# A change to a kernel

A Trainium2 kernel in Tile. Each change is traced through the code before it is run; then its result is given, and at the end why.

## The inputs

From the reference program:

~~~python
D_MODEL = 1024
BATCH = 1
SEQ = 1024
DEPTH = 2
DEC_BATCH = 8
DEC_SEQ = 4
PAST_LEN = 8192
PAGE_SIZE = 128
N_MIXERS = 2
N_A = (DEPTH + 1) // 2
N_B = DEPTH // 2
W_LRU = 1536
N_BLK = 16
BLK_W = W_LRU // N_BLK
CONV_W = 4
LRU_C = 8.0
EXPAND = 128
H_B = D_MODEL // EXPAND
DK_B = EXPAND
DV_B = D_MODEL // H_B
INNER_B = H_B * DK_B
CHUNK = 64
EPS = 1e-6
kernel_name = "hawk_hgrn2_hybrid_step"
_drawn_inputs = setup_inputs
def setup_inputs(seed: int = 0) -> dict:
    key = jax.random.key(seed)
    ks = jax.random.split(key, 24)
    nrm = jax.random.normal
    f32 = jnp.float32
    a_sig = jax.random.uniform(ks[12], (N_A, W_LRU), f32, 0.9, 0.999)
    return {
        "x_prompt": nrm(ks[0], (BATCH, SEQ, D_MODEL), f32),
        "x_sample": nrm(ks[1], (DEC_BATCH, DEC_SEQ, D_MODEL), f32),
        "state_lru_h": 0.5 * nrm(ks[2], (N_A, DEC_BATCH, W_LRU), f32),
        "state_lru_conv": nrm(ks[3], (N_A, DEC_BATCH, CONV_W - 1, W_LRU), f32),
        "state_hgrn": 0.5 * nrm(ks[4], (N_B, DEC_BATCH, H_B, DK_B, DV_B), f32),
        "norm_gain": 1.0 + 0.1 * nrm(ks[5], (DEPTH, D_MODEL), f32),
        "a_w_in": nrm(ks[6], (N_A, D_MODEL, 2 * W_LRU), f32) * D_MODEL ** -0.5,
        "a_conv_w": nrm(ks[7], (N_A, CONV_W, W_LRU), f32) * CONV_W ** -0.5,
        "a_conv_b": 0.01 * nrm(ks[8], (N_A, W_LRU), f32),
        "a_w_r": nrm(ks[9], (N_A, N_BLK, BLK_W, BLK_W), f32) * BLK_W ** -0.5,
        "a_b_r": 0.01 * nrm(ks[10], (N_A, W_LRU), f32),
        "a_w_i": nrm(ks[11], (N_A, N_BLK, BLK_W, BLK_W), f32) * BLK_W ** -0.5,
        "a_b_i": 0.01 * nrm(ks[13], (N_A, W_LRU), f32),
        "a_lambda": jnp.log(a_sig) - jnp.log1p(-a_sig),
        "a_w_out": nrm(ks[14], (N_A, W_LRU, D_MODEL), f32) * W_LRU ** -0.5,
        "b_w_in": nrm(ks[15], (N_B, D_MODEL, 4 * INNER_B), f32) * D_MODEL ** -0.5,
        "b_lb_logits": nrm(ks[16], (DEPTH, INNER_B), f32),
        "b_o_gain": 1.0 + 0.1 * nrm(ks[17], (N_B, INNER_B), f32),
        "b_w_out": nrm(ks[18], (N_B, INNER_B, D_MODEL), f32) * INNER_B ** -0.5,
        "final_gain": 1.0 + 0.1 * nrm(ks[19], (D_MODEL,), f32),
    }
def setup_inputs(seed=0):
    import zlib
    import numpy as np
    out = dict(_drawn_inputs(seed))
    spreads = {}
    factors = {'a_b_r': 24.584, 'a_b_i': 8.0}
    for name, (base, spread) in spreads.items():
        noise = np.random.default_rng([zlib.crc32(name.encode()), seed]).standard_normal(out[name].shape)
        drawn = base * np.exp(spread * noise) if base else spread * noise
        out[name] = __import__('jax').numpy.asarray(drawn.astype(out[name].dtype))
    for name, factor in factors.items():
        out[name] = (out[name] * factor).astype(out[name].dtype)
    return out
~~~

## The kernel

This version passes the check below. Parts that the changes do not touch are left out, as marked.

~~~python
from contextlib import ExitStack
from itertools import chain, cycle, islice
from random import Random
import numpy as np
import concourse.bacc as bacc
import concourse.bass as bass
import concourse.tile as tile
from concourse import mybir
from concourse._compat import with_exitstack
from concourse.bass_utils import run_bass_kernel_spmd
from concourse.masks import make_identity
F32 = mybir.dt.float32
# ... lines 13 to 18 left out
KB = 5
# ... lines 20 to 33 left out
SEQ = 1024
NB = 8
NS = 4
TOK = SEQ + NB * NS
CH = 352
NCH = 3
WL = 1536
KD = D // 128
ML = WL // 128
H = 8
EPS = 1e-6
HT, QT = TOK // 2, TOK // 4
Y2 = 10
class Flow:
# ... lines 48 to 85 left out
        self.sets.append(next((self.SETS[o] for o in emit.__code__.co_names if o in self.SETS), 0) if eng == "ACT" else 0)
# ... lines 87 to 91 left out
    def plan(self, key, stop=None):
# ... lines 93 to 97 left out
        dma = locked = taken = 0.0
# ... lines 99 to 103 left out
        for _ in range(n):
# ... lines 105 to 124 left out
            if kb:
                dma = max(dma, t0 + 2.6) + kb / 250.0
# ... lines 127 to 163 left out
    def search(self, best, tries, first):
        rng = Random(1)
        key, late = list(best[1]), [i for i in best[3] if self.ops[i][0] == "PE" and best[1][i] > first + 20.0][0]
        end = best[2][late]
        for _ in range(tries):
# ... lines 169 to 174 left out
            if got[2][late] <= end:
                end = got[2][late]
                for i in got[3]:
                    key[i] = got[1][i]
        return min(best, self.plan(key), key=lambda g: g[0])
    def run(self, tries=0, first=0.0):
        self.after = [[] for _ in self.ops]
        for i, o in enumerate(self.ops):
            for d in o[3]:
                self.after[d].append(i)
        best = got = self.plan([o[4] for o in self.ops])
        for _ in range(self.TURNS):
            got = self.plan(self.back(got[2], got[4]))
            self.ends.append(got[0])
            best = min(best, got, key=lambda g: g[0])
        if tries:
            best = self.search(best, tries, first)
        self.log = [(i, self.ops[i][0], best[1][i], best[2][i]) for i in best[3]]
        for i in best[3]:
            self.ops[i][2]()
# ... lines 195 to 202 left out
def tile_trunk(ctx: ExitStack, tc: tile.TileContext, xT, prm, hc, w0, wg, wo0, w1, wo1, s_in,
               yT, h_out, c_out, sp_out, ss_out):
    nc = tc.nc
    V, S, G, T, Q = nc.vector, nc.scalar, nc.gpsimd, nc.tensor, nc.sync
    const = ctx.enter_context(tc.tile_pool(name="const", bufs=1))
# ... lines 208 to 214 left out
    R = work.tile([128, 4, TOK], F32, tag="R", name="R")
    P = const.tile([128, NPRM], F32, name="prm_sb")
# ... lines 217 to 223 left out
    def mm3(out, w, xh, xl, first, last):
        wh, wl = w
        T.matmul(out, wh, xh, start=first, stop=False)
        T.matmul(out, wh, xl, start=False, stop=False)
        T.matmul(out, wl, xh, start=False, stop=last)
    def run(*gens):
        for g in gens:
            for _ in g:
                pass
    ident = const.tile([128, 128], F32, name="ident")
    make_identity(nc, ident)
    ones = const.tile([128, 128], F32, name="ones")
    V.memset(ones, 1.0)
    mhalf = const.tile([128, 9], F32, name="mhalf")
    V.memset(mhalf, -0.5)
    sm = const.tile([128, 12 * 16], F32, name="smalls")
    smn = [0]
    epsc = const.tile([128, 1], F32, name="eps")
# ... lines 242 to 246 left out
    x1a = [nc.dram_tensor(f"x1a_{m}", (128, TOK), F32, kind="Internal").ap() for m in range(KD)]
    xnd = [nc.dram_tensor(f"xn_{m}", (128, TOK), F32, kind="Internal").ap() for m in range(KD)]
    x1d = [nc.dram_tensor(f"x1_{m}", (128, TOK), F32, kind="Internal").ap() for m in range(KD)]
    KR = chunks.tile([128, KB * CH], F32, tag="k", bufs=1, name="k")
    def spans(n):
        return [(a, min(128, n - a)) for a in range(0, n, 128)]
    def norm_sum(sums, acc, n, start, stop):
        for s, (a, u) in zip(sums, spans(n)):
            T.matmul(s[:u], acc[:, a:a + u], ones[:, :1], start=start, stop=stop)
# ... lines 256 to 259 left out
            b = acts.tile([128, TOK], F32R, tag="P", name="xl")
            hs.append(a)
            ls.append(b)
        return hs, ls
# ... lines 264 to 270 stand in the diff
        pl = l0.enter_context(tc.tile_pool(name="l0", bufs=1, reuse_waits="tile"))
        fl = Flow("PE")
        def fixed(name, shape, dt=F32, pool=None):
            return (pool or pl).tile(shape, dt, tag=name, name=name)
# ... lines 275 to 278 left out
        def dma(dst, src, r=(), w=(), prio=5, kb=180, q=Q, us=0.45):
            fl.add("SP" if q is Q else "ACT", us, lambda: q.dma_start(dst, src), r, w, prio, kb * (1.0 if r else 0.75))
        def act(n, emit, r, w, prio=5, more=0.0):
            fl.add("ACT", 0.08 + 0.00086 * n + more, emit, r, w, prio)
        def dve(n, emit, r, w, prio=5, both=False):
            own = 0.13 if "scalar_tensor_tensor" in emit.__code__.co_names else 0.075
            fl.add("DVE", own + 0.00104 * n, emit, r, w, prio, both=both)
        def pool(n, emit, r, w, prio=5):
            fl.add("POOL", 0.15 + 0.0022 * n, emit, r, w, prio)
        def subtract(e, n, b, x, a, r, w, prio):
            emit = lambda: e.tensor_tensor(b, x, a.bitcast(F32), op=ALU.subtract)
            if e is G:
# ... lines 291 to 296 left out
        td = fixed("td", [96, 2, CH])
        gh = fixed("gh", [128, 6, 128], F32R)
        gl = fixed("gl", [128, 6, 128], F32R)
        gs = fixed("gs", [96, 2, 96])
        t0 = fixed("t0", [128, 3, NB])
# ... lines 302 to 304 left out
        nrs = cycle([(fixed(f"nr{i}", [128, 4]), ("nr", i)) for i in range(2)])
# ... lines 306 to 308 left out
        ks = [(KR[:, chunk(i)], ("k", i)) for i in range(KB)]
        ts, xrs = cycle(ks[:3]), cycle(ks[3:])
        xos = ring("xo", NXO)
        hct = fixed("hct", [128, ML * NB * 4])
        cs = hct[:, ML * NB:].rearrange("p (m b j) -> p m b j", m=ML, b=NB)
        h0 = hct[:, :ML * NB].rearrange("p (m b) -> p m b", m=ML)
        cst = fixed("cst", [128, ML, 9, 3])
        hst = fixed("hst", [128, ML, 9])
        tails = fixed("tails", [128, 12])
        X = fixed("X", [128, 6 * TOK], F32R)
        ST = C("ST")
        rows = [C("sg") for _ in range(6)]
        slots = [(r[:, chunk(c)], ("sg", i, c)) for i, r in enumerate(rows) for c in range(NCH)]
        halves = slots[:9], slots[9:]
        sgr = cycle(slots)
        YH = [fixed(f"yh{j}", [128, TOK], F32R) for j in range(3)]
        YL = [fixed(f"yl{j}", [128, TOK], F32R) for j in range(3)]
# ... lines 326 to 329 left out
        def weights(src, n, prio=2, e=G, at=None, q=Q, own=()):
            own = iter(own)
            got = []
            for a in range(0, n, 512):
                m = min(512, n - a)
                raw, *rk = next(own, None) or next(raws)
                if at:
                    (hi, hk), (lo, lk) = ((o[:, a:a + m], k) for o, k in at)
                else:
                    (hi, hk), (lo, lk) = next(his), next(los)
                dma(raw[:, :m], src[:, a:a + m], (), rk, prio, m / 2, q)
                act(m, lambda hi=hi, raw=raw, m=m: S.copy(hi[:, :m], raw[:, :m]), rk, (hk,), prio)
                subtract(e, m, lo[:, :m], raw[:, :m], hi[:, :m], (*rk, hk), (lk,), prio)
# ... lines 343 to 348 left out
        def product(w, xs, step=8, more=()):
            ps, pk = next(mm)
            n = len(xs)
            for s in range(0, n, step):
                ks = range(s, min(n, s + step))
                def emit(ks=ks):
                    for k in ks:
                        mm3(ps[:, :CH], w(k)[:2], *xs[k][:2], k == 0, k == n - 1)
                fl.add("PE", 0.484 * len(ks), emit, (*(q for k in ks for q in (*xs[k][2], *w(k)[2])), *more), (pk,), 1, main=True)
# ... lines 358 to 382 left out
        def norm(acc, own=None, sums=None, sumk=()):
# ... lines 384 to 398 left out
            bc, bk = next(hg)
            fl.add("PE", 0.7, lambda: T.matmul(bc[:, :CH], ones, dg[:, :CH], start=True, stop=True), (dk,), (bk,), 0)
            return bc[:, :CH], bk
        def scaled_parts(c, k, x, xk, bc, bk, g, gk, e, prio=1):
# ... lines 403 to 472 left out
        def lru(g):
# ... lines 474 to 484 left out
            for c in range(NCH):
                s = c % 2
                R = R2[s]
                ab = a_rows[s].rearrange("p (j n) -> p j n", j=3)
# ... lines 489 to 574 left out
        def out_last(src):
            blocks = [{} for _ in range(KD)]
# ... lines 577 to 612 left out
            for c in range(NCH):
# ... lines 614 to 623 left out
                bc, bk = norm(acc)
# ... lines 625 to 627 left out
        def first1(i, c):
# ... lines 629 to 632 left out
            if i == 0:
                o, ok = pairs[1][:, 0, q], [("R", 1, 0, c)]
                act(CH, lambda: S.activation(o, ps[:, :CH], AF.Silu), (pk,), ok, 0)
            else:
                t, tk = next(ts)
                act(CH, lambda: S.activation(t, ps[:, :CH], AF.Tanh, scale=0.5), (pk,), (tk,), 0)
                for o, a, b, ks in ((ST, lc, lbc, [("ST", j, c) for j in range(3)]), (a_rows[0], lcn, lc, [("a", 0, c)])):
                    pool(0.3 * CH, lambda o=o, a=a, b=b: G.tensor_scalar(o[:, q], t, a[:, :1], b[:, :1], op0=ALU.mult, op1=ALU.add),
                         (tk, ("sm1",)), ks, 0)
        ws1 = {}
        warm, wk = next(hg)
        for _ in range(WARM):
            fl.add("PE", 0.25, lambda: T.matmul(warm[:, :128], ones, ones, start=True, stop=True), (), (wk,), 9)
        g0 = fixed("g0", [128, 8])
        dma(g0, prm[:, PRM["g0"][0]:PRM["g0"][1]], (), (("g0",),), 0, 4, S)
        dma(P, prm, (), (("P",),), 0, 74, S)
        def seq(keys, prio, *emits):
            for eng, emit in emits:
                fl.add(eng, 0.09, emit, (("P",),), keys, prio, both=eng == "DVE")
        def smalls():
            def v(f, *a, **k):
                seq((("sm",),), 0.5, ("DVE", lambda: f(*a, **k)))
            def ttv(o, a, b, op):
                v(V.tensor_tensor, o, a, b, op=op)
            def other(emit, key="sm"):
                seq(((key,),), 0.5, ("ACT", emit))
# ... lines 659 to 662 left out
            for j in range(3):
                w = slice(32 * j, 32 * j + 32)
                other(lambda w=w, j=j: S.copy(hbd[w].rearrange("p (i g) -> p i g", i=2), hb[w].rearrange("p (i g j) -> p i g j", i=2, j=3)[:, :, :, j]), "smb")
# ... lines 666 to 680 left out
        def smalls1():
            def v(f, *a, **k):
                seq((("sm1",),), 6, ("DVE", lambda: f(*a, **k)))
# ... lines 684 to 688 left out
            ttv(e0, pv("l0"), mx, ALU.subtract)
            ttv(e1, pv("l1"), mx, ALU.subtract)
# ... lines 691 to 697 left out
            ttv(lb, e1, e0, ALU.subtract)
# ... lines 699 to 701 left out
        def masks():
            def v(f, *a, **k):
                seq((ks[3][1], ks[4][1], ("masks",)), 6, ("DVE", lambda: f(*a, **k)))
            def ttv(o, a, b, op):
                v(V.tensor_tensor, o, a, b, op=op)
            def iota(o, pattern, base, step):
                seq((ks[3][1], ks[4][1], ("masks",)), 6, ("POOL", lambda: G.iota(o, pattern=pattern, base=base, channel_multiplier=step)))
            mi = ks[3][0].bitcast(I32)
            ri, ci = mi[:, :32], mi[:, 32:64]
            lt, xf, mt, m2 = (ks[4][0][:, 32 * i:32 * i + 32] for i in range(4))
# ... lines 712 to 716 left out
            v(V.tensor_copy, xf, ri)
            for key, lo, hi in ((1, 1, 2), (2, 2, 4), (4, 4, 8), (8, 8, 32)):
                v(V.tensor_scalar, mt, xf, float(lo), None, op0=ALU.is_ge)
                ttv(mt, mt, lt, ALU.mult)
                v(V.tensor_scalar, m2, xf, float(hi), None, op0=ALU.is_lt)
# ... lines 722 to 728 stand in the diff
            v(V.tensor_scalar, bi, bi, 31, None, op0=ALU.bitwise_and)
            v(V.tensor_copy, bf, bi)
            iota(bi, [[4, NB]], 0, 0)
            v(V.tensor_copy, bt, bi)
            ttv(bf, bf, bt, ALU.subtract)
# ... lines 734 to 739 left out
        homes += [[(o[:, :1024], ("wy", i, o is YH[i])) for o in (YH[i], YL[i])] for i in range(3)]
        later = [(), (), [("X", b) for b in range(12, 18)]]
        later += [[(n, i, c) for n in ("yh", "yl") for c in range(NCH)] for i in range(3)]
# ... lines 743 to 752 left out
        def begin(c, first, last):
            for i in range(first, last):
                ws.append(weights(items[i][0], 1024, (0, 1, 1.2, 1.6, 1.7, 1.8)[i], V if i in VI else G, homes[i], Q if i else S, raw1[i]))
            for k, (x, xk) in enumerate(raw[c]):
                dma(x, xT[k][:, chunk(c)], (), (xk,), (0, 1.4, 1.9)[c])
                if c == 0:
                    a, b = xh[k][:, chunk(0)], xl[k][:, chunk(0)]
                    act(CH, lambda x=x, a=a, k=k: S.activation(a, x, AF.Copy, scale=g0s[k]), (xk, ("g0",)), (("xh", k, 0),), 1, 0.1)
                    if k in XG:
                        t1, tk = next(xrs)
                        act(CH, lambda t1=t1, x=x, k=k: S.activation(t1, x, AF.Copy, scale=g0s[k]), (xk, ("g0",)), (tk,), 1)
                        subtract(G, CH, b, t1, a, (tk, ("xh", k, 0)), (("xl", k, 0),), 1)
                    else:
                        dve(CH, lambda x=x, a=a, b=b, k=k: V.scalar_tensor_tensor(b, x, g0s[k], a.bitcast(F32), op0=ALU.mult, op1=ALU.subtract),
                            (xk, ("g0",), ("xh", k, 0)), (("xl", k, 0),), 1, True)
                squares(k, x, xk, accs[c], V, xos, (c, k) in MU)
            if c == 0:
                dma(hct, hc, (), (("hct",),), 2, 196)
            bc, bk = norm(accs[c], next(xrs))
            if c == 0:
                act(CH, lambda bc=bc: S.copy(bcs[0], bc), (bk,), (bcs[1],), 0)
            else:
                for k, (x, xk) in enumerate(raw[c]):
                    scaled_parts(c, k, x, xk, bc, bk, g0s[k], ("g0",), V)
# ... lines 777 to 790 left out
        yd = [nc.dram_tensor(f"yd_{h}", (128, TOK), F32, kind="Internal").ap() for h in range(H - 2)]
        x1b = [nc.dram_tensor(f"x1b_{m}", (128, TOK), F32, kind="Internal").ap() for m in range(KD)]
        lru(0)
        split_y(0)
        run(project0(gate(1)))
        run(project0(conv(1)))
        gates, rest = project0(gate(2)), out(0, xT, x1a)
        run(islice(gates, 6))
        lru(1)
        run(gates)
        run(project0(conv(2)))
        lru(2)
        run(rest)
        split_y(1)
        run(project0(gate(3,(0,))))
        rest = out(1, x1a, x1b)
        run(project0(conv(3)))
        lru(3)
        run(rest)
        run(by_chunk(gate(3, (1, 2), True)))
        split_y(2)
        split_y(3)
        dma(c_out, cst.rearrange("p m b j -> p (m b j)"), [("cst", m) for m in range(ML)] + [("cst", m, 1) for m in range(ML)], (), 8)
        dma(h_out, hst.rearrange("p m b -> p (m b)"), [("hst", m) for m in range(ML)] + [("hst", m, 1) for m in range(ML)], (), 8)
# ... lines 815 to 819 left out
        with tc.manual_schedule(engines={E.PE, E.DVE, E.Activation, E.Pool, E.SP}):
            fl.run(SEARCH, 60.0)
    with ExitStack() as l1:
        p1 = l1.enter_context(tc.tile_pool(name="l1", bufs=1, reuse_waits="tile"))
# ... lines 824 to 826 left out
        mm, hg = cycle(banks8[:NMM]), cycle(banks8[NMM:])
        ts = cycle(ks)
        TB = {(n, i): fixed(f"t{n}{i}", [128, 4, HT], F32R, p1) for n in (2, 3, 4) for i in range(2)}
# ... lines 830 to 847 stand in the diff
        SG = [rows[1 + 2 * (h % 2)] for h in range(H)]
        ATK = [("at", 0), *(("at", u, i) for u in (1, 2) for i in range(2))]
        Bs, Gs, B2, VT, Gc = a_rows[0], ST, rows[2], rows[0], rows[4]
        vflat = rows[5][:, :1024]
        vt, kt = (o.rearrange("p (a n j) -> p n a j", a=4, n=8) for o in (vflat, kflat))
# ... lines 853 to 859 stand in the diff
        def pe(us, emit, r, w):
            fl.add("PE", us, emit, r, w, 1, main=True)
        def two(*name):
            return [(*name, i) for i in range(2)]
        def arow(h, i):
            return (R[:, 1], eight("A1")) if i else (R[:, 0 if h % 2 else 2], eight("A", h % 2))
        def brow(h, i):
            return (Bs, eight("B")) if i else (B2, eight("B2"))
# ... lines 868 to 870 left out
            return [(*name, i, x) for i in range(2) for x in range(4)]
        def inherit(new, olds):
            fl.readers.setdefault(new, []).extend(i for k in olds for i in (*fl.readers.get(k, ()), *([fl.writer[k]] if k in fl.writer else [])))
# ... lines 874 to 890 stand in the diff
                    act(CH, lambda: S.activation(t, ps, AF.Tanh, scale=0.5), (pk,), (tk,), 0)
                    g, (b, bk) = Gs, brow(h, 1)
                    pool(0.3 * CH, lambda: G.tensor_scalar(g[:, q], t, lc[:, h:h + 1], lbc[:, h:h + 1], op0=ALU.mult, op1=ALU.add),
                         (tk,), GK, 0)
                    pool(0.3 * CH, lambda: G.tensor_scalar(b[:, q], t, lcn[:, h:h + 1], lc[:, h:h + 1], op0=ALU.mult, op1=ALU.add),
                         (tk,), bk, 0)
# ... lines 897 to 901 left out
        def scale(h, level, i, o):
            n = TOK if level <= 2 else 1024
            nb = n // (2 * level)
            g, *gk = decay[h]
            gv = g[:, :n // level].rearrange("p (b s) -> p b s", s=2)
            view = lambda t: t[:, :n].rearrange("p (b s j) -> p b s j", s=2, j=level)
            for s, row in ((1, arow), (0, brow)):
                (src, sk), (dst, dk) = row(h, i), row(h, o)
                sv, dv = view(src), view(dst)
                f = gv[:, :, 1 - s:2 - s].to_broadcast([128, nb, level])
                dve(n // 2, lambda sv=sv, dv=dv, s=s, f=f: V.tensor_tensor(dv[:, :, s, :], sv[:, :, s, :], f, op=ALU.mult),
                    (*sk, *gk), dk if i == o else dk[:4], 3, True)
                if i != o:
                    act(n // 2, lambda sv=sv, dv=dv, s=s: S.copy(dv[:, :, 1 - s, :], sv[:, :, 1 - s, :]), sk, dk[4:], 3)
            if level == 64:
                g2, k2 = gp[:, h % 2, :8], ("gp", h % 2, 0)
            else:
                a = {1: 0, 2: 528, 4: 792, 8: 920, 16: 984, 32: 1016}[level]
                g2, k2 = Gc[:, a:a + nb], ("Gc", level)
            dve(nb, lambda: V.tensor_tensor(g2, gv[:, :, 0], gv[:, :, 1], op=ALU.mult), gk, (k2,), 3, True)
            if level == 2:
                pool(8, lambda: G.tensor_copy(gp[:, h % 2, 8:], g2[:, 256:264]), (k2,), (("gp", h % 2, 1),), 3)
            decay[h] = g2, k2
        def diag(ps, B, q, w):
            for n in range(8):
                for j in range(4):
                    o = n * 128 + 32 * j
                    T.matmul(ps[32 * j:32 * j + 32, n * w:n * w + w], B[:, o:o + 32], q(slice(o, o + 32)),
                             start=True, stop=True, tile_position=(0, 32 * j))
# ... lines 931 to 937 stand in the diff
            dve(TOK, lambda: V.tensor_tensor(a1, a, Gs, op=ALU.mult), (*k0, *GK), k1, 1, True)
        def levels01(h, s, sk):
            av = R[:, 0:2] if h % 2 else R[:, 1:3]
            B, bk = brow(h, 1)
# ... lines 942 to 968 stand in the diff
            (A, ak), (B, bk), (A1, a1k), (B1, b1k) = arow(h, 0), brow(h, 0), arow(h, 1), brow(h, 1)
            def emit16():
                for n in range(8):
                    for j in range(4):
                        o = n * 128 + 32 * j
                        T.matmul(p8[32 * j:32 * j + 16, n * 32 + 16:n * 32 + 32], B1[:, o:o + 16], A1[:, o + 16:o + 32],
                                 start=True, stop=True, tile_position=(0, 32 * j))
            pe(0.6, lambda: diag(p8, B, lambda q: A[:, q], 32), (*ak, *bk), (pk,))
            pe(0.63, emit16, (*a1k, *b1k), (pk,))
            yield
            keep(8, p8[:, :256].rearrange("p (n t) -> p n t", n=8), pk)
            pool(32, lambda: G.tensor_copy(ab.rearrange("p (b j) -> p b j", j=36)[:, :, :4],
                                           A[:, 1024:].rearrange("p (b j) -> p b j", j=4)), ak, (("ab",),), 3)
            for j in range(4):
                w = slice(32 * j, 32 * j + 32)
                act(256, lambda w=w: S.copy(at[w, :, w], ad[w]), (("ad",),), (("at", 0),), 3)
            scale(h, 16, 1, 1)
            scale(h, 32, 1, 0)
        def moved(i, n, o, x, k, w):
            (dve if i else act)(n, lambda: (V.tensor_copy if i else S.copy)(o, x), (k,), (w,), 3)
        def levels3264(h, ps, pk):
            (A, ak), (B, bk), (A1, a1k), (B1, b1k) = arow(h, 0), brow(h, 0), arow(h, 1), brow(h, 1)
            def emit32():
                for n in range(8):
                    for j in (0, 64):
                        o = n * 128 + j
                        p, q = j + 32 * (n % 2), n // 2 * 32
                        T.matmul(ps[p:p + 32, q:q + 32], B1[:, o:o + 32], A1[:, o + 32:o + 64],
                                 start=True, stop=True, tile_position=(0, p))
            def emit64():
                for n in range(8):
                    o = n * 128
                    p, q = 64 * (n % 2), n // 2 * 64
                    T.matmul(p64[p:p + 64, q:q + 64], B[:, o:o + 64], A[:, o + 64:o + 128], start=True, stop=True, tile_position=(0, p))
            pe(0.39, emit32, (*a1k, *b1k), (pk,))
            p64, qk = next(hg)
            pe(0.61, emit64, (*ak, *bk), (qk,))
            yield
            odd = at.rearrange("p (u i) t -> p i u t", i=2)
            for i in range(2):
                for j in (0, 64):
                    o, x = odd[j:j + 32, i, :, j + 32:j + 64], ps[j + 32 * i:j + 32 * i + 32, :128].rearrange("p (u t) -> p u t", u=4)
                    moved(i, 128, o, x, pk, ("at", 1, i))
                moved(i, 256, odd[:64, i, :, 64:], p64[64 * i:64 * i + 64, :256].rearrange("p (u t) -> p u t", u=4), qk, ("at", 2, i))
            scale(h, 64, 0, 0)
        def turned(h, row, rk, dst, key, keys):
            d = turn[key, h % 2]
            dve(1024, lambda: V.transpose(dst, row[:, :1024].rearrange("p (n b i) -> p b n i", n=8, b=4)), rk, keys, 3, True)
            dma(d, dst, keys, ((key, "d", h % 2),), 3, 512)
# ... lines 1018 to 1034 stand in the diff
            for j in range(2):
# ... lines 1036 to 1043 stand in the diff
            yield
            for g in gens:
                next(g, None)
        def states(h, s, sk):
            got = []
            for i in range(2):
                ps, pk = next(hg)
                def emit(i=i, ps=ps):
                    for n in range(4):
                        for a in range(4):
                            w = slice(32 * a, 32 * a + 32)
                            T.matmul(ps[w, n * 128:(n + 1) * 128], kt[:, 4 * i + n, a], vt[:, 4 * i + n], start=True, stop=True,
                                     tile_position=(0, 32 * a))
                pe(0.9, emit, (*KK, *VK), (pk,))
# ... lines 1058 to 1067 stand in the diff
                ps, pk = got[i]
                q, o = slice(m * 128, (m + 1) * 128), ps[:, n * 128:(n + 1) * 128]
                if m == 0:
                    dve(128, lambda q=q, o=o: V.tensor_copy(SA[:, q], o), (pk,), (("SA", 0),), 2)
                else:
                    dve(128, lambda q=q, o=o, m=m: V.scalar_tensor_tensor(
# ... lines 1074 to 1080 stand in the diff
               (("kst",), ("vb",)), (pk,))
            yield
            if i == 0:
                masked(1)
            for n in range(4):
                b = 4 * i + n
                dve(128, lambda n=n, b=b: V.scalar_tensor_tensor(
                    si[:, b, :], si[:, b, :], gp[:, h % 2, 8 + b:9 + b], ps[:, n * 128:(n + 1) * 128], op0=ALU.mult, op1=ALU.add),
                    (pk, ("gp", h % 2, 1)), (("si", i),), 4)
            if i:
                dma(ss_out[h], si.rearrange("p b v -> p (b v)"), two("si"), (), 6, 512)
                if h + 1 < H:
                    dma(si.rearrange("p b v -> p (b v)"), s_in[h + 1], (), two("si"), 4, 512)
        def outs(h, s, sk):
            A, ak = arow(h, 0)
            got = []
            for i in range(2):
                ps, pk = next(hg)
                def emit(i=i, ps=ps):
                    for n in range(4):
                        m = 4 * i + n
                        o = ps[:, n * 128:(n + 1) * 128]
                        T.matmul(o, at[:, m, :], vt[:, m], start=True, stop=m == 0)
                        if m:
# ... lines 1105 to 1115 stand in the diff
                    ps, pk = got[i]
                    for n in range(4):
                        m = 4 * i + n
                        act(128, lambda m=m, n=n, ps=ps: S.activation(on[:, m, :], ps[:, n * 128:(n + 1) * 128], AF.Square,
                                                                      accum_out=ssq[:, m:m + 1]), (pk,), (*KK[2 * i:2 * i + 2], ("ssq", i)), 2, 0.06)
                    r = slice(4 * i, 4 * i + 4)
                else:
                    pk = sk
                    act(128, lambda: S.activation(ons, o, AF.Square, accum_out=ssq[:32, 8:9]), (pk,), (("on", 2), ("ssq", 2)), 2)
                    r = slice(8, 9)
                dve(4, lambda r=r: V.tensor_scalar(rst[:, r], ssq[:, r], 1.0 / 128, EPS, op0=ALU.mult, op1=ALU.add),
                    (("ssq", i),), (("rst", i),), 2)
                fl.add("POOL", 0.95, lambda r=r: G.tensor_tensor(rst[:, r], rst[:, r], mhalf[:, r], op=ALU.pow),
                       (("rst", i),), (("rst", i),), 2)
                if i < 2:
                    dve(512, lambda r=r, ps=ps: V.tensor_tensor(on[:, r, :], ps.rearrange("p (n d) -> p n d", n=4),
                                                               rst[:, r, None].to_broadcast([128, 4, 128]), op=ALU.mult),
                        (pk, ("rst", i)), KK[2 * i:2 * i + 2], 2)
                else:
                    dve(128, lambda: V.tensor_scalar(ons, o, rst[:32, 8:9], None, op0=ALU.mult), (pk, ("rst", i)), (("on", 2),), 2)
        def gated(h, s, sk):
            got = []
            for i in range(2):
                ps, pk = next(hg)
                def emit(i=i, ps=ps):
                    for n in range(4):
                        T.transpose(ps[:, n * 128:(n + 1) * 128], on[:, 4 * i + n, :], ident)
# ... lines 1143 to 1145 left out
            pe(0.17, lambda: T.transpose(o, ons, ident[:32, :32]), (("on", 2),), (sk,))
            got.append((o, sk, 1024, 32))
            yield
            for ps, pk, a, n in got:
                w = SG[h][:, a:a + n]
                dve(n, lambda ps=ps, w=w: V.scalar_tensor_tensor(w, ps, pc("og", h), w, op0=ALU.mult, op1=ALU.mult),
                    (pk,), ykeys(h % 2, a, n), 3)
        def kept(h):
# ... lines 1154 to 1160 stand in the diff
            run(together([levels24(h, *s)] if h < H else []))
# ... lines 1162 to 1168 stand in the diff
            if h < H:
                turned(h, VT, [("VT", c) for c in range(4)], vflat, "vt", VK)
                turned(h, *brow(h, 0), kflat, "kt", KK)
            if 0 < h < H - 1:
                kept(h - 1)
        def piece(pad, k, a):
            t, tk = pad
            dma(t, xnd[k][:, a:a + QT], (), (tk,), 4, 132)
            return pad
        def build(j, x, pads):
# ... lines 1179 to 1181 left out
            add(QT, t22, t22, t12, ALU.subtract, (k22, k12), k22)
# ... lines 1183 to 1185 left out
            add(QT, t21, t21, t11, ALU.subtract, (k21, k11), k21)
# ... lines 1187 to 1189 left out
        def parted_sum(n, j, x, hi, lo, t, tk, e, prio=5):
            act(QT, lambda: S.copy(hi, t), (tk,), (("T", n, 0, j, x),), prio)
            subtract(e, QT, lo, t, hi, (tk, ("T", n, 0, j, x)), (("T", n, 1, j, x),), prio)
        def build1(pads):
            for x in range(2):
                for j in range(4):
                    lo, up = slice(x * QT, x * QT + QT), slice(HT + x * QT, HT + x * QT + QT)
                    (t, tk), (u, uk) = piece(next(pads), j, HT + x * QT), piece(next(pads), j, x * QT)
                    add(QT, t, t, u, ALU.subtract, (tk, uk), tk)
                    for i in range(2):
                        inherit(("T", 1, i, j, x), [((("xh", "xl")[i], j, c)) for c in (1, 2)])
                    parted_sum(1, j, x, xh[j][:, up], xl[j][:, up], t, tk, V)
        def operand(p, j, x):
            if p in (1, 2, 3, 5):
                k, a = {1: (j, 0), 2: (j + 4, 0), 3: (j + 4, HT), 5: (j, HT)}[p]
                q = slice(a + x * QT, a + x * QT + QT)
                keys = [("T", 1, i, j, x) for i in range(2)] if p == 5 else [("x", p, j, x)]
                return xh[k][:, q], xl[k][:, q], keys
            n = {6: 2, 7: 3, 4: 4}[p]
            q = slice(x * QT, x * QT + QT)
            return TB[n, 0][:, j, q], TB[n, 1][:, j, q], [("T", n, i, j, x) for i in range(2)]
        def seven(h, a, b, order, at=()):
            nonlocal rawq, places
            bursts, passed, postponed, rest = iter(at), 0, [], None
# ... lines 1214 to 1223 left out
            for n, src in (("11", wa[:, :512]), ("12", wa[:, 512:]), ("21", wb[:, :512]), ("22", wb[:, 512:])):
                t, k = slot[n]
                dma(t, src, (), (k,), 2, 256)
# ... lines 1227 to 1229 left out
            def split(p):
                (raw, rk), (hi, hk), (lo, lk) = slot[named[p]], next(his), next(los)
                act(512, lambda: S.copy(hi, raw), (rk,), (hk,), 2)
                for i in range(CUT):
                    w = slice(i * (512 // CUT), (i + 1) * (512 // CUT))
                    subtract(G, 512 // CUT, lo[:, w], raw[:, w], hi[:, w], (rk, hk), (lk,), 2)
# ... lines 1236 to 1238 left out
            def combine(o, x, y, op):
                (o, ok), (x, xk), (y, yk) = slot[o], slot[x], slot[y]
                dve(512, lambda: V.tensor_tensor(o, x, y, op=op), (xk, yk), (ok,), 2, True)
# ... lines 1242 to 1244 left out
            combine("21", "11", "21", ALU.subtract)
            combine("11", "s", "11", ALU.subtract)
            combine("12", "12", "11", ALU.subtract)
            for p in steps[2:NW]:
                split(p)
            late, mid, low = places
            places = low, mid, late
            for c in order:
# ... lines 1253 to 1261 left out
                for x in range(2):
# ... lines 1263 to 1274 left out
                    if p == 1:
                        act(QT, lambda o=late[x][0], z=z[0]: S.copy(o, z), (pk,), (late[x][1],), 0)
# ... lines 1277 to 1281 left out
                    elif p == 7:
                        plus(low[x], z, late[x])
                    elif p == 3:
                        plus(late[x], z, late[x])
                    else:
                        t, o = second if p == 5 else first, mid[x] if next(q for q in steps if q in (4, 5)) == p else low[x]
# ... lines 1288 to 1294 stand in the diff
                        if p == 5:
                            plus(late[x], z, late[x])
                    if p == [q for q in steps if q in (3, 5)][1]:
                        ending(a, second, *late[x])
# ... lines 1299 to 1303 left out
        def settle(h, i, a, c, ck):
            q = slice(a, a + QT)
            if i == 1:
                b, bk = brow(h, 1)
                b, bk, g = b[:, q], bk[a // QT::4], ("G", a // QT)
                act(QT, lambda: S.activation(b, c, AF.Tanh, scale=0.5), (ck,), bk, 0)
                act(QT, lambda: S.activation(Gs[:, q], b, AF.Identity, bias=lbc[:, h:h + 1], scale=lc[:, h:h + 1]), bk, (g,), 0, 0.2)
                act(QT, lambda: S.activation(b, b, AF.Identity, bias=lc[:, h:h + 1], scale=lcn[:, h:h + 1]), bk, bk, 0, 0.2)
# ... lines 1312 to 1315 left out
        dma(si.rearrange("p b v -> p (b v)"), s_in[0], (), two("si"), 4, 512)
# ... lines 1317 to 1320 left out
        for o, keys in later:
# ... lines 1322 to 1327 left out
        for (_, keys), n in zip(later, (0, 4)):
            for k in keys:
                inherit(k, [k_ for _, k_ in pads[n:n + 4]])
        for h in range(HC):
            order = [item(h, i) for i in ((0, 1) if h else (3, 2))]
            ws2 = {} if h else ahead
            for n, (i, c) in enumerate((i, c) for i in range(len(order)) for c in range(NCH)):
# ... lines 1335 to 1343 left out
        homes = [(VT[:, i * QT:i * QT + QT], ("pad", "VT", i)) for i in range(4)]
        for i, (_, k) in enumerate(homes):
            inherit(k, [("VT", c) for c in range(NCH)])
        build1(cycle(homes + [(tmp[:, i], ("tmp", i)) for i in range(2)]))
        for i, (_, k) in enumerate(homes):
            inherit(("VT", i), [k])
        mm, hg = cycle(banks8[:NM7]), cycle(banks8[NM7:])
        places = []
        for i in range(6):
            key = ("s", i)
            inherit(key, [("k", j) for j in range(5) if j * CH < (i + 1) * QT and (j + 1) * CH > i * QT])
            places.append((KR[:, i * QT:i * QT + QT], key))
        places = places[:2], places[2:4], places[4:]
        rawq = [next(raws) for _ in range(NRAW)]
        for i in range(5 - NRAW):
            key = ("W", i)
            inherit(key, [k for _, k in spots])
            rawq.append((R[:, 3, i * HT:i * HT + 512], key))
        for h in range(HC - 1, H):
# ... lines 1363 to 1371 left out
        for k in range(H):
            if k < 4:
                olds = [("x", 1, k, x) for x in range(2)] + [("T", 1, i, k, x) for i in range(2) for x in range(2)]
            else:
                n, i = ((2, 0), (3, 0), (4, 0), (4, 1))[k - 4]
                olds = [("T", n, i, j, x) for j in range(4) for x in range(2)]
            for o in ("yh", "yl"):
                for c in range(NCH):
# ... lines 1380 to 1394 left out
        for i, o in enumerate(ks):
            key = ("k", i, 1)
            inherit(key, [("s", j) for j in range(6) if j * QT < (i + 1) * CH and (j + 1) * QT > i * CH])
            own.append((o[0], key))
        own.sort(key=lambda o: max(fl.readers.get(o[1]) or [0]))
# ... lines 1400 to 1447 left out
        for o, olds in ((R[:, 0], eight("A", 1)), (SA, [("SA", i) for i in range(2)]), (rows[5], VK),
                        (SG[6], ykeys(0, 0, TOK))):
            for a in (0, 512):
                key = ("spare", len(spare))
# ... lines 1452 to 1472 left out
        def spread(n, dg, dk, main):
            bc, bk = next(hg)
# ... lines 1475 to 1552 left out
def kernel(x_prompt, x_sample, state_lru_h, state_lru_conv, state_hgrn, norm_gain, a_w_in, a_conv_w, a_conv_b, a_w_r,
# ... lines 1554 to 1572 left out
    outs = {"yT": (KD, 128, TOK), "h_out": (128, ML * 9), "c_out": (128, ML * 27), "sp_out": (H, 128, 128),
# ... lines 1574 to 1590 left out
~~~

## The check

Each version is built for the chip and then run in the instruction-level simulator with its race detector on. The run must end, and the outputs must be finite and agree with the reference within bounds. A version can fail by a data race, a semaphore race, a deadlock, NaN or inf, wrong values, a read of memory that it has not written, or a refusal by the build. The simulator fills memory that was never written with NaN and refuses most reads of bytes that still belong to an earlier tile. Tile gives a tile its slot at its first write; tiles of one tag take their slots in the order in which the code first writes them, while other ready work may be reordered; a deadlock over slots is found when the kernel is built. The race detector takes semaphore waits and drains, with what follows from them, as order. Queue order serves between TensorE's matmuls and transposes, except in the row-tile case below; on another engine it does not order a compute instruction's write after an earlier compute instruction's read, whatever the distance. It also counts as data races, when nothing orders them, two engines on one PSUM bank and 32-partition quadrant, reads included; two matmuls from different row tiles of one tiling mode into one bank and quadrant; and two Pool instructions in which different Q7 cores both read or both write the same 16 partitions, the cores being counted from each operand's start partition. A wait on an engine's compute instruction covers its earlier compute instructions. Most reads of SBUF or PSUM bytes last written under another tensor's name are refused, padding included.

## Change 1, to the kernel above

~~~diff
--- before.py
+++ after.py
@@ -264,7 +264,7 @@
     MASK = {}
     for key in (0, 1, 2, 4, 8):
         MASK[key] = const.tile([128, 32], U8, name=f"mask{key}")
-    sel = const.tile([128, 32], F32, name="sel")
+    as2 = const.tile([128, 2, 32], F32, name="attns")
     bm = const.tile([96, NB], F32, name="bm")
     xh, xl = new_acts()
     with ExitStack() as l0:
@@ -722,7 +722,8 @@
                 ttv(mt, mt, m2, ALU.mult)
                 v(V.tensor_copy, MASK[key], mt)
             v(V.tensor_scalar, MASK[0], xf, 0.0, None, op0=ALU.is_equal)
-            v(V.tensor_scalar, sel, xf, 0.0, None, op0=ALU.is_equal)
+            for i in range(2):
+                v(V.tensor_scalar, as2[:96, i], xf[:96], 0.0, None, op0=ALU.is_equal)
             bi = mi[:96, :NB]
             bf, bt = lt[:96, :NB], mt[:96, :NB]
             iota(bi, [[0, NB]], 0, 1)
@@ -830,18 +831,17 @@
         tmp = fixed("tmp", [128, 2, QT], F32, p1)
         at = fixed("attn", [128, 8, 128], F32, p1)
         ad = fixed("attnd", [128, 8, 32], F32, p1)
-        as2 = fixed("attns", [32, 2, 32], F32, p1)
         ab = fixed("ab", [128, 288], F32, p1)
         ssq = fixed("ssq", [128, 9], F32, p1)
         gp = fixed("gp", [128, 2, 16], F32, p1)
         si = fixed("si", [128, NB, 128], F32, p1)
         kst = fixed("kst", [96, 128], F32R, p1)
         vst = fixed("vst", [96, 128], F32R, p1)
-        vts = fixed("vts", [32, 128], F32, p1)
         ons = fixed("ons", [32, 128], F32, p1)
-        os_ = fixed("os", [128, 128], F32, p1)
+        sv = fixed("sv", [128, 128], F32, p1)
         rst = fixed("rst", [128, 9], F32, p1)
-        krep, vrep = (fixed(o, [128, 96], F32, p1) for o in ("krep", "vrep"))
+        blocks, copies = ({o: fixed(n + o, [m, w], F32, p1) for o in ("ks", "vs")} for n, m, w in (("b", 128, 32), ("c", 96, 128)))
+        turn2 = {o: nc.dram_tensor(f"{o}_t", (128, 32), F32, kind="Internal").ap() for o in ("ks", "vs")}
         vb = fixed("vb", [96, NB // 2, 128], F32R, p1)
         on = fixed("kt", [128, 8, 128], F32, p1)
         kflat = on.rearrange("p n d -> p (n d)")
@@ -853,7 +853,7 @@
         VK, KK = ([(o, i) for i in range(4)] for o in ("vt", "kt"))
         turn = {(o, i): nc.dram_tensor(f"{o}_{i}", (128, 1024), F32, kind="Internal").ap() for o in ("vt", "kt") for i in range(2)}
         SA = a_rows[1]
-        for o, n, keys in ((at, 1024, ATK), (ad, 256, [("ad",)]), (as2, 64, [("as", 0), ("as", 1)]),
+        for o, n, keys in ((at, 1024, ATK), (ad, 256, [("ad",)]), (as2[96:], 64, [("as", 0), ("as", 1)]),
                            (ab, 288, [("ab",)])):
             pool(0.7 * n, lambda o=o: G.memset(o, 0.0), (), keys, 3)
         dve(9, lambda: V.memset(ssq, 1.0), (), [("ssq", i) for i in range(3)], 3)
@@ -874,17 +874,20 @@
         CUTS = sorted({0, QT, HT, HT + QT, *(c * CH for c in range(NCH)), *(a for a, _ in OUT)}) + [TOK]
         def ykeys(m, a, n):
             return [("Y", m, i) for i, (u, v) in enumerate(zip(CUTS, CUTS[1:])) if u < a + n and v > a]
-        def thrice(o, x, r, key):
-            act(96, lambda: S.copy(o.rearrange("p (j t) -> p j t", j=3), x[:, None, :].to_broadcast([128, 3, 32])), r, ((key,),), 2)
+        def thrice(o, x, r):
+            dve(32, lambda: V.transpose(blocks[o], x), r, ((o, "b"),), 2, True)
+            dma(turn2[o], blocks[o], ((o, "b"),), ((o, "d"),), 3, 32)
+            for j in range(3):
+                dma(copies[o][32 * j:32 * j + 32].rearrange("i (a m) -> i a m", a=4), turn2[o].rearrange("(a i) m -> i a m", a=4),
+                    ((o, "d"),), ((o, j),), 3, 32)
         def item(h, i):
             def evac(c, ps, pk):
                 q = chunk(c)
                 ps = ps[:, :CH]
                 if i == 2:
-                    n = min(CH, SEQ - c * CH)
-                    act(n, lambda: S.copy(VT[:, c * CH:c * CH + n], ps[:, :n]), (pk,), (("VT", c),), 0)
-                    if n < CH:
-                        thrice(vrep, ps[:, n:], (pk,), "vrep")
+                    act(CH, lambda: S.copy(VT[:, q], ps), (pk,), (("VT", c),), 0)
+                    if c == NCH - 1:
+                        thrice("vs", VT[:, SEQ:], (("VT", c),))
                     return
                 if i == 1:
                     t, tk = next(ts)
@@ -931,7 +934,7 @@
         def keep(level, ps, pk):
             dve(256, lambda: V.copy_predicated(ad, MASK[level][:, None, :].to_broadcast([128, 8, 32]), ps), (pk,), (("ad",),), 2)
         def keep_s(h, level, ps, pk):
-            dve(32, lambda: V.copy_predicated(as2[:, h % 2], MASK[level][:32, :], ps), (pk,), (("as", h % 2),), 2)
+            dve(32, lambda: V.copy_predicated(as2[96:, h % 2], MASK[level][96:, :], ps), (pk,), (("as", h % 2),), 2)
         def own_gate(h):
             decay[h] = Gs, *GK
             (a, k0), (a1, k1) = arow(h, 0), arow(h, 1)
@@ -942,27 +945,27 @@
             r = (*arow(h, 0)[1], *arow(h, 1)[1], *bk)
             ps, pk = next(hg)
             pe(0.95, lambda: diag(ps, B, lambda q: av[:, :, q], 64), r, (pk,))
-            pe(0.2, lambda: T.matmul(s[:32, :64], B[:, 1024:], av[:, :, 1024:], start=True, stop=True), r, (sk,))
+            pe(0.2, lambda: T.matmul(s[96:, :64], B[:, 1024:], av[:, :, 1024:], start=True, stop=True, tile_position=(0, 96)), r, (sk,))
             yield
             both = ps.rearrange("p (n i t) -> p n i t", n=8, i=2)
             for level in (0, 1):
                 i = level if h % 2 else 1 - level
                 keep(level, both[:, :, i], pk)
-                keep_s(h, level, s[:32, 32 * i:32 * i + 32], sk)
+                keep_s(h, level, s[96:, 32 * i:32 * i + 32], sk)
             scale(h, 1, 1, 1)
             scale(h, 2, 1, 0)
         def levels24(h, s, sk):
             (A, ak), (B, bk), (A1, a1k), (B1, b1k) = arow(h, 0), brow(h, 0), arow(h, 1), brow(h, 1)
             ps, pk = next(hg)
             pe(0.73, lambda: diag(ps[:, :256], B1, lambda q: A1[:, q], 32), (*a1k, *b1k), (pk,))
-            pe(0.1, lambda: T.matmul(s[:32, :32], B1[:, 1024:], A1[:, 1024:], start=True, stop=True), (*a1k, *b1k), (sk,))
+            pe(0.1, lambda: T.matmul(s[96:, :32], B1[:, 1024:], A1[:, 1024:], start=True, stop=True, tile_position=(0, 96)), (*a1k, *b1k), (sk,))
             pe(0.6, lambda: diag(ps[:, 256:], B, lambda q: A[:, q], 32), (*ak, *bk), (pk,))
             yield
             both = ps.rearrange("p (i n t) -> p i n t", i=2, n=8)
             keep(2, both[:, 0], pk)
             keep(4, both[:, 1], pk)
-            keep_s(h, 2, s[:32, :32], sk)
-            thrice(krep, B[:, 1024:], bk, "krep")
+            keep_s(h, 2, s[96:, :32], sk)
+            thrice("ks", B[:, 1024:], bk)
             scale(h, 4, 0, 0)
             scale(h, 8, 0, 1)
         def levels816(h, p8, pk):
@@ -1018,17 +1021,14 @@
             back = d.rearrange("(a i) (b m) -> b i a m", a=4, b=4)
             for b in range(4):
                 dma(dst[32 * b:32 * b + 32].rearrange("p (a m) -> p a m", a=4), back[b], ((key, "d", h % 2),), (keys[b],), 3, 250, us=0.7)
-        def samples(o, ok, s, sk, a, dss, key, low, whole=None):
-            ps = s[:, a:a + 128]
-            pe(0.25, lambda: T.matmul(ps[:96], o, ident, start=True, stop=True), ((ok,),), (sk,))
-            yield
-            act(128, lambda: S.copy(dss, ps[:96]), (sk,), ((key,),), 2)
+        def samples(o, dss, key, low):
             w = slice(32 * low, 32 * low + 32)
-            dve(128, lambda: V.tensor_tensor(dss[w], ps[w], dss[w].bitcast(F32), op=ALU.subtract), (sk, (key,)), ((key,),), 2)
-            if whole is not None:
-                act(128, lambda: S.copy(whole, ps[:32]), (sk,), (("vts",),), 2)
-        def values(h, s, sk):
-            yield from samples(vrep, "vrep", s, sk, 192, vst, "vst", 2, vts)
+            act(128, lambda: S.copy(dss, copies[o]), [(o, j) for j in range(3)], ((key,),), 2)
+            dve(128, lambda: V.tensor_tensor(dss[w], copies[o][w], dss[w].bitcast(F32), op=ALU.subtract), ((o, low), (key,)), ((key,),), 2, True)
+        def rows2():
+            samples("ks", kst, "kst", 1)
+            samples("vs", vst, "vst", 2)
+            dma(sv[96:].rearrange("i (a m) -> i a m", a=4), turn2["vs"].rearrange("(a i) m -> i a m", a=4), (("vs", "d"),), (("vts",),), 3, 32)
             masked(0)
         def masked(i):
             n = [96, 2, 128]
@@ -1036,8 +1036,6 @@
                 o, q = vb[:, 2 * j:2 * j + 2], slice(4 * i + 2 * j, 4 * i + 2 * j + 2)
                 pool(256, lambda o=o, q=q: G.tensor_tensor(o, vst.bitcast(F32)[:, None, :].to_broadcast(n), bm[:, q, None].to_broadcast(n),
                                                            op=ALU.mult), (("vst",),), (("vb",),), 3)
-        def keys_(h, s, sk):
-            yield from samples(krep, "krep", s, sk, 64, kst, "kst", 1)
         def together(gens):
             for g in gens:
                 next(g)
@@ -1058,10 +1056,10 @@
                 got.append((ps, pk))
             def emit_s():
                 for b in range(NB):
-                    o = 32 * (b % 4)
-                    T.matmul(s[o:o + 32, 128:256], ab[:, 32 * b:32 * b + 32], si[:, b, :], start=b < 4, stop=b >= 4,
+                    o = 32 * (b % 3)
+                    T.matmul(s[o:o + 32, 128:256], ab[:, 32 * b:32 * b + 32], si[:, b, :], start=b < 3, stop=b >= 5,
                              tile_position=(0, o))
-            pe(0.58, emit_s, (("ab",), *two("si")), (sk,))
+            pe(0.7, emit_s, (("ab",), *two("si")), (sk,))
             yield
             for m in range(8):
                 i, n = divmod(m, 4)
@@ -1074,7 +1072,7 @@
                         SA[:, q], SA[:, (m - 1) * 128:m * 128], gp[:, h % 2, m:m + 1], o, op0=ALU.mult, op1=ALU.add),
                         (pk, ("SA", (m - 1) // 4), ("gp", h % 2, 0)), (("SA", i),), 2)
             dma(sp_out[h], SA[:, 7 * 128:1024], (("SA", 1),), (), 6, 64)
-            act(128, lambda: S.copy(os_, s[:, 128:256]), (sk,), (("os",),), 3)
+            act(128, lambda: S.copy(sv[:96], s[:96, 128:256]), (sk,), (("os",),), 3)
         def advance(h, i):
             ps, pk = next(hg)
             pe(0.36, lambda: T.matmul(ps, kst, vb.rearrange("p b v -> p (b v)"), start=True, stop=True),
@@ -1105,11 +1103,9 @@
                             T.matmul(o, A[:, m * 128:(m + 1) * 128], SA[:, (m - 1) * 128:m * 128], start=False, stop=True)
                 pe(1.7, emit, (*ATK, *VK, ("SA", 0), ("SA", i), *ak), (pk,))
                 got.append((ps, pk))
+            yield
             o = s[:32, 256:384]
-            def emit_s():
-                T.matmul(o, as2[:, h % 2], vts, start=True, stop=False)
-                T.matmul(o, sel, os_, start=False, stop=True)
-            pe(0.66, emit_s, (("as", h % 2), ("vts",), ("os",)), (sk,))
+            pe(0.32, lambda: T.matmul(o, as2[:, h % 2], sv, start=True, stop=True), (("as", h % 2), ("vts",), ("os",)), (sk,))
             yield
             for i in range(3):
                 if i < 2:
@@ -1154,7 +1150,10 @@
             dma(yd[h], SG[h], (*ykeys(h % 2, 0, TOK), *KK), (("yd", h),), 4, 528)
         def burst1(h):
             s = next(hg)
-            run(together([*([levels01(h, *s)] if h < H else []), *([keys_(h - 1, *s), values(h - 1, *s)] if h else [])]))
+            if h < H:
+                run(together([levels01(h, *s)]))
+            if h:
+                rows2()
         def burst2(h):
             s = next(hg)
             t = next(hg) if h < H else s
@@ -1162,7 +1161,13 @@
             return (lambda: run(together([states(h - 1, *t), advance(h - 1, 0)]))) if h else None
         def burst3(h):
             s = next(hg)
-            run(together([*([outs(h - 1, *s), advance(h - 1, 1)] if h else []), *([levels816(h, *s)] if h < H else [])]))
+            o, a = (outs(h - 1, *s), advance(h - 1, 1)) if h else (None, None)
+            if h:
+                next(o)
+                next(a)
+            run(together([*([o] if h else []), *([levels816(h, *s)] if h < H else [])]))
+            if h:
+                next(a, None)
         def burst4(h):
             s = next(hg)
             run(together([*([gated(h - 1, *s)] if h else []), *([levels3264(h, *s)] if h < H else [])]))
@@ -1288,7 +1293,7 @@
                         if b == 2:
                             plus((VT[:, t:t + QT], ("VT", t // QT)), z, low[x])
                             if t + QT == TOK:
-                                thrice(vrep, VT[:, SEQ:], (("VT", 3),), "vrep")
+                                thrice("vs", VT[:, SEQ:], (("VT", 3),))
                         else:
                             plus(o, z, low[x])
                             ending(b, t, *o)
~~~

### Trace

1. Hunks in order.
- `sel` [128,32] becomes `as2` [128,2,32] in the `const` pool, tag-sized 256 bytes instead of 128.
- `masks` writes `as2[:96, i]` for i = 0, 1 instead of all of `sel`.
- In l1, `as2`, `vts`, `os_`, `krep`, `vrep` go. `sv` [128,128], `blocks` (two of [128,32]), `copies` (two of [96,128]) and two DRAM tensors `turn2` come.
- The Pool memset covers `as2[96:]` instead of a [32,2,32] tile starting at partition 0.
- `thrice` becomes a DVE transpose, a DMA to DRAM and three DMAs back. `item` evacuates all of VT.
- `keep_s`, `levels01` and `levels24` move the sample block to partitions 96–127 with `tile_position=(0, 96)`.
- `samples`/`rows2` read `copies` instead of PSUM.
- `emit_s` uses three column tiles, b % 3.
- `outs` does one matmul with K = 128 and has one more yield. `burst1` and `burst3` are rewired. `seven` calls the new `thrice`.

2. The constant rows of `as2`. `V.tensor_scalar, as2[:96, i], xf[:96], 0.0, None, op0=ALU.is_equal` runs after the MASK[0] line and before `bf` and `bt` reuse the scratch. `sel` came from the same `xf`, and summed four 32-row blocks, so `xf` equals 0 on a diagonal repeating every 32 rows. Rows 0–95 thus hold three identities, for both parities. The MASK tiles serve `ad` over four 32-row blocks, so `MASK[level][96:, :]` equals the first 32 rows. Values agree.

3. Space. As printed: const +128 bytes; l1 −256 −512 −512 −768 + 512 + 256 + 1024 = −256. During l1 the net is −128; during l0 it is +128. The totals are left out; growth is tiny.

4. The memset, which now reads `for o, n, keys in ((at, 1024, ATK), (ad, 256, [("ad",)]), (as2[96:], 64, ...), (ab, 288, ...))` with `pool(0.7 * n, lambda o=o: G.memset(o, 0.0), (), keys, 3)`. Four Pool instructions, with empty read lists and different tiles.
- `ad`, 128 partitions from 0: core k writes 16k to 16k+15, so cores 6 and 7 write partitions 96–127.
- `as2[96:]`, 32 partitions from start 96: counted from the operand's start partition, cores 0 and 1 write partitions 96–127.
- `ab`, 128 partitions from 0: cores 6 and 7 again.

Question: does anything order the third after the second, or the fourth after the third? The Trainium skill, on its GPSIMD page, says consecutive Pool instructions are no barrier between the Q7 cores: a core starts the next instruction when its own share is done. A wait that covers the earlier instruction, or an explicit drain, orders them. The tiles differ, so as far as their bytes go no dependency exists between these memsets and no wait is due between them. A wait that `as2[96:]` might take on DVE's writes in `masks` says nothing of the Pool memset of `ad`. The check counts two Pool instructions whose different cores both write the same 16 partitions; here cores 0 and 6 both write 96–111, cores 1 and 7 both write 112–127. Before the change the tile was [32,2,32] at start 0, where cores 0 and 1 write 0–31 in every neighbour too, so the pairing was clean. This stays open as a fault.

5. Could the scheduler separate them? `Flow` may reorder, but Pool's other printed writes start at partition 0 too (among them `at`, `ad`, `ab`, `g[:, q]`, `b[:, q]`, `rst[:, r]`). Any full-width neighbour conflicts unless it carries a wait that covers the memset. The first consumer is `keep_s` on DVE; a Pool instruction waiting on that would be ordered behind. The three memsets have equal priority 3 and no inputs. Waits for reused slots of `ab` would name earlier users of those bytes, not this memset.

6. `thrice` data. `V.transpose(blocks[o], x)` gives blocks[32a+t, m] = x[32a+m, t]. DRAM row (a i) is read as i, (a m), so copies[32j+t, 32a+m] = x[32a+m, t] for j = 0, 1, 2: token rows, channel columns, as the identity matmul gave. Sources: `VT[:, SEQ:]` is written by `act(CH, ... VT[:, q] ...)` with key ("VT", 2), or by `plus` under ("VT", 3) since 792 // 264 = 3. The four-slice partition views step through dim 0 only. The DRAM hop is keyed by `(o, "d")`.

7. Reuse over heads. `rows2()` in `burst1(h)` reads head h−1's copies; `thrice("ks")` for h follows in `levels24(h)`, called in `burst2`. `thrice("vs")` stands where the `vrep` write stood. The items' order within a head is left out. The `vts` DMA reads `turn2["vs"]` in `rows2`, where `vts` was formed before.

8. `samples`: kst low block 1, vst low block 2, so the 96-row contraction is hi·hi + lo·hi + hi·lo. Both SBUF inputs of the subtraction start at the same partition, 32 or 64, so the two-quadrant hang on the VectorE page does not arise.

9. `emit_s`: b = 0, 1, 2 start tiles 0, 32, 64; b = 3, 4 continue; b = 5, 6, 7 stop tiles 64, 0, 32. Each quadrant's `start` comes once, and the clearing of has_written bits in one quadrant does not touch another. `sv[:96]` takes them all; `sv[96:]` is the DMA. The K = 128 matmul reads only written rows: `as2[:96]` from `masks`, `as2[96:]` from memset and `keep_s`.

10. `burst3`: next(o) takes two banks, next(a) one, the same order as before. Then `together` issues the sample matmul into s[:32, 256:384] and `levels816` into s[:, :256]; all row tiles start at 0, and single start/stop groups lose nothing. `next(a, None)` finishes `advance`. Its `gp` parity is h−1, distinct from that which `levels816(h)` serves. This closes.

11. Weighing. Arithmetic, shapes, PSUM use and generator order hold in the printed lines. The open fault is the Pool memset at start partition 96 beside full-width Pool writes with no wait between. It would be reported at the start of l1, before any value is compared. The remaining doubt is whether scheduling or an unseen wait separates it, or whether the detector asks for shared bytes too. Forecast: a data race on the Pool engine.

Verdict before the run: it fails with a data race (chance of passing: 24 in 100).

### Result

The version passed the check. It also gave the right result on a Trainium2 chip.

## Why change 1 passed

A near version was refused by the build:

~~~text
AssertionError: copy_predicated partition size mismatch: AP[0] has 128 partitions, AP[1] has 32 partitions
  line 1585, in kernel: tile_trunk(tc, *iaps, *oaps)
  line 1536, in tile_trunk: fl.run(SEARCH, 60.0)
  line 194, in run: self.ops[i][2]()
  line 937, in <lambda>: dve(32, lambda: V.copy_predicated(as2[:, h % 2], MASK[level][96:, :], ps), (pk,), (("as", h % 2),), 2)
~~~

From that version to this one:

~~~diff
--- before.py
+++ after.py
@@ -935,5 +935,5 @@
             dve(256, lambda: V.copy_predicated(ad, MASK[level][:, None, :].to_broadcast([128, 8, 32]), ps), (pk,), (("ad",),), 2)
         def keep_s(h, level, ps, pk):
-            dve(32, lambda: V.copy_predicated(as2[:, h % 2], MASK[level][96:, :], ps), (pk,), (("as", h % 2),), 2)
+            dve(32, lambda: V.copy_predicated(as2[96:, h % 2], MASK[level][96:, :], ps), (pk,), (("as", h % 2),), 2)
         def own_gate(h):
             decay[h] = Gs, *GK
~~~

The change packs four 32-row blocks into `as2`: three identities from `as2[:96, i]` and the sample block in rows 96–127. One matmul, `T.matmul(o, as2[:, h % 2], sv, start=True, stop=True)`, contracts all four against `sv`. The easiest place to break this is the write of the sample block. The matmul puts scores in `s[96:, :64]` with `tile_position=(0, 96)`; `keep_s` must name equally many partitions in destination, mask and source, and rows 96–127 of `as2` and `s`. It does: `V.copy_predicated(as2[96:, h % 2], MASK[level][96:, :], ps)`.

The near version left `as2[:, h % 2]`. The message states the rule that refuses it: `AP[0] has 128 partitions, AP[1] has 32 partitions`. The build stops there, so no program existed. The slice `96:` also confines every update to rows 96–127, so the identity rows stay as `masks` wrote them.

The rest that the matmul reads has writers too: the memset of `as2[96:]` zeroes what the predicated copies skip, `S.copy(sv[:96], s[:96, 128:256])` fills `sv[:96]`, and a DMA from `turn2["vs"]` fills `sv[96:]`. The `outs` matmul names `("as", h % 2)`, `("vts",)` and `("os",)`.

The memset starts at 96, so cores 0 and 1 serve 96–127. The run reported no race; which order or wait separates it from other Pool instructions was not shown.

The trace in hindsight. Step 4 went wrong, and step 5 with it. Step 4 counted the cores correctly from the start partition, but passed from "no dependency exists between these memsets and no wait is due" to a fault. It assumed that the three memsets run next to each other with no wait. The code does not print that: `fl.run` places Pool work by its own plan, and only equal priority 3 is visible. The check's rule names partitions, not bytes, so the memsets' separate tiles do not excuse them; an order given by Tile's waits or by lines left out would. That should have left the fault open, not made it the forecast. Step 5's "Any full-width neighbour conflicts unless it carries a wait that covers the memset" follows the check for writes, except that a drain, or what follows from an earlier wait on Pool, orders them too; its error was to treat such order as absent, though Tile's waits and part of the Pool work are not printed. Step 11 then turned this open point into the forecast.

No step visited the operands of `keep_s`, where the partition counts of `as2[96:, h % 2]`, `MASK[level][96:, :]` and `s[96:, ...]` must agree; step 2 checked only the mask's values. The sums in step 3, the layout in step 6 and the start and stop flags in step 9 recount correctly.

To carry over. When a block moves to other partitions of a shared tile, check that every operand of each predicated copy names the same number of partitions and that the slice spares the constant rows. A Pool write moved to a new start partition is a possible core conflict until the order between it and the other Pool writes to those partitions is established.
